# A change to a kernel

A Trainium2 kernel in raw Bass. Each change is traced through the code before it is run; then its result is given, and at the end why.

## The inputs

From the reference program:

~~~python
D_MODEL = 2048
BATCH = 1
SEQ = 256
DEPTH = 1
CHUNK = 64
EPS = 1e-5
SSD_EXPAND = 2
SSD_D_INNER = SSD_EXPAND * D_MODEL
SSD_HEAD_DIM = 64
SSD_HEADS = SSD_D_INNER // SSD_HEAD_DIM
SSD_GROUPS = 8
SSD_HEADS_PER_GROUP = SSD_HEADS // SSD_GROUPS
SSD_STATE = 128
SSD_CONV = 4
SSD_CONV_DIM = SSD_D_INNER + 2 * SSD_GROUPS * SSD_STATE
MLA_HEADS = 16
MLA_Q_RANK = 512
MLA_KV_RANK = 512
MLA_NOPE = 128
MLA_ROPE = 64
MLA_V = 128
MLA_QK = MLA_NOPE + MLA_ROPE
ROPE_THETA = 10000.0
Q_BLOCK = 128
N_BRANCH = 2
PEER_HEADS = 8
PEER_N_KEYS = 128
PEER_EXPERTS = PEER_N_KEYS * PEER_N_KEYS
PEER_TOPK = 16
PEER_D_KEY = 256
PEER_HALF = PEER_D_KEY // 2
PEER_TOKEN_BLOCK = 128
DEEPNORM_ALPHA = (2 * DEPTH) ** 0.25
DEEPNORM_BETA = (8 * DEPTH) ** -0.25
IN_WIDTHS = (SSD_D_INNER, SSD_CONV_DIM, SSD_HEADS, MLA_Q_RANK, MLA_KV_RANK, MLA_ROPE, N_BRANCH * D_MODEL)
IN_DIM = sum(IN_WIDTHS)
IN_OFFSETS = tuple(int(v) for v in np.cumsum(IN_WIDTHS)[:-1])
~~~

The reference program's inputs, by name, type and shape:

~~~text
x: float32 [1, 256, 2048]
c: float32 [1, 2048]
positions: int32 [1, 256]
w_ada: float32 [1, 2048, 12288]
b_ada: float32 [1, 12288]
w_in: float32 [1, 2048, 15488]
b_gate: float32 [1, 4096]
conv_w: float32 [1, 4, 6144]
conv_b: float32 [1, 6144]
dt_bias: float32 [1, 64]
A_log: float32 [1, 64]
D_skip: float32 [1, 64]
ssd_norm_w: float32 [1, 4096]
w_ssd_out: float32 [1, 4096, 2048]
q_norm_w: float32 [1, 512]
w_uq: float32 [1, 512, 3072]
kv_norm_w: float32 [1, 512]
w_ukv: float32 [1, 512, 4096]
w_mla_out: float32 [1, 2048, 2048]
w_mix_out: float32 [1, 2048, 2048]
ln1_g: float32 [1, 2048]
ln1_b: float32 [1, 2048]
peer_w_q: float32 [1, 2048, 2048]
peer_keys_1: float32 [1, 128, 128]
peer_keys_2: float32 [1, 128, 128]
peer_u: float32 [1, 16384, 2048]
peer_v: float32 [1, 16384, 2048]
ln2_g: float32 [1, 2048]
ln2_b: float32 [1, 2048]
~~~

## The kernel

This version passes the check below. Parts that the changes do not touch are left out, as marked.

~~~python
import math
from contextlib import ExitStack
import numpy as np
import concourse.bass as bass
from concourse import mybir
F32 = mybir.dt.float32
F32R = mybir.dt.float32r
U32 = mybir.dt.uint32
I32 = mybir.dt.int32
ALU = mybir.AluOpType
ACT = mybir.ActivationFunctionType
AX_X = mybir.AxisListType.X
ds = bass.ds
P = 128
D = 2048
SEQ = 256
BLK = SEQ // P
DC = D // P
EPS = 1e-5
SSD_IN = 2 * D
HEADS = 64
HD = 64
GROUPS = 8
HG = HEADS // GROUPS
CONV_DIM = SSD_IN + 2 * GROUPS * P
CT = CONV_DIM // P
MLA_HEADS = 16
RANK = 512
RC = RANK // P
NOPE, ROPE, MV = 128, 64, 128
PEER_HEADS, KEYS, TOPK = 8, 128, 16
ALPHA = 2 ** 0.25
SCALE = (NOPE + ROPE) ** -0.5
W = 512
SBUF_START = 16384 - 32
QH, KVH = NOPE + ROPE, NOPE + MV
COL_Z = 0
COL_X = SSD_IN
COL_B = COL_X + SSD_IN
COL_C = COL_B + GROUPS * P
COL_DT = SSD_IN + CONV_DIM
COL_QA = COL_DT + HEADS
COL_KVA = COL_QA + RANK
COL_KR = COL_KVA + RANK
COL_G = COL_KR + ROPE
COL_END = COL_G + 2 * D
S_Z, S_X, S_LOW, S_G = 0, 8, 16, 18
C_ID, C_UP, C_ST, C_ONE, C_MK, C_MQ, C_IOTA, C_FREQ = 0, 128, 256, 384, 512, 768, 896, 912
C_EPS = 944
C_ALL = 945
COLS_T1, COLS_T2 = 120, 248
PC_CW = (0, 48, COLS_T1, COLS_T1 + 48)
PC_C, PC_QN, PC_KVN = 96, 112, 116
PC_NW, PC_CB, PC_BG, PC_ADA = COLS_T1 + 96, COLS_T2, COLS_T2 + 48, COLS_T2 + 80
COLS_ALL = 360
U_LOW = 0
U_ATT, N_ATT = 10, 8
U_MLA, N_MLA = 42, 8
U_SSD, N_SSD = 58, 20
U_G0, N_G0 = 138, 8
U_SO, N_SO = 154, 16
U_MIX, N_MIX = 186, 8
U_WQ, N_WQ = 202, 8
U_END = 218
ADA1, ADA_MLA, ADA_SSD, ADA_ALL = 8, 4, 8, 16
QUARTERS, ADA_V = 4, 7
def constants():
    c = np.zeros((P, C_ALL), np.float32)
    r = np.arange(P)
    c[:, C_ID:C_ID + P] = np.eye(P)
    c[:, C_UP:C_UP + P] = r[:, None] <= r[None, :]
    c[:, C_ST:C_ST + P] = r[:, None] > r[None, :]
    c[:, C_ONE:C_ONE + P] = 1.0
    c[0, C_MK + 192:C_MK + 256] = -1e30
    c[0, C_MQ:C_MQ + 64] = 1.0
    c[:, C_IOTA:C_IOTA + TOPK] = np.arange(TOPK)
    c[:, C_FREQ:C_FREQ + 32] = (10000.0 ** (-np.arange(0, ROPE, 2) / ROPE)).astype(np.float32)
    c[:, C_EPS] = EPS
    return c
class Steps:
    def __init__(self, eng, sem):
        self.eng, self.sem, self.n, self.trips = eng, sem, 0, 0
    def step(self, ins):
        self.n += 1
        ins.then_inc(self.sem, 1)
    def wait(self, but=0):
        self.eng.wait_ge(self.sem, self.trips + self.n - but)
    def link(self, ins):
        self.step(ins)
        self.wait()
    def enter(self, i, per, first=0):
        self.trips, self.per, self.at = i * per - first * per, per, self.n
    def leave(self, count):
        assert self.n - self.at == self.per, (self.n - self.at, self.per)
        self.n, self.trips = self.at + self.per * count, 0
def build(nc, a, out, stop="all"):
    ctx = ExitStack()
    with ctx:
        KB = 1024
        def at(name, offset, shape, dt=F32):
            return nc.alloc_sbuf_tensor_at(name, shape, dt, offset=SBUF_START + int(offset))
        small = [160]
        def sm(name, shape, dt=F32):
            t = at(name, small[0], shape, dt)
            small[0] += (4 * int(np.prod(shape[1:])) + 31) // 32 * 32
            assert small[0] <= 14 * KB, (name, small[0])
            return t
        def sem(name):
            return ctx.enter_context(nc.semaphore(name))
        con = sm("con", [P, C_ALL])
        cols = sm("cols", [P, COLS_ALL])
        csil = sm("csil", [P, DC])
# ... lines 113 to 122 left out
        keysT = sm("keysT", [P, 2, KEYS])
# ... lines 124 to 126 left out
        ident = con[:, C_ID:C_ID + P]
# ... lines 128 to 138 left out
        x_in = at("x_in", 126 * KB, [P, BLK, D])
# ... lines 140 to 147 left out
        mx_hi = at("mx_hi", 126 * KB, [P, DC, SEQ], F32R)
        mx_lo = at("mx_lo", 142 * KB, [P, DC, SEQ], F32R)
        h2_hi = at("h2_hi", 126 * KB, [P, DC, SEQ], F32R)
        h2_lo = at("h2_lo", 142 * KB, [P, DC, SEQ], F32R)
        ada_in = at("ada_in", 174 * KB, [P, 4, 4, W])
        ada1_acc = at("ada1_acc", 110 * KB, [P, 2, 2 * W])
        ada2_in = at("ada2_in", 190 * KB, [P, 4, 2, W])
        adarow = at("adarow", 206 * KB, [1, W])
        rows = at("rows", 158 * KB, [P, 3, P])
        krows = at("krows", 160 * KB, [P, 2, KEYS])
        posi = at("posi", 161 * KB, [P, BLK], I32)
        posf = at("posf", 161 * KB + 32, [P, BLK])
        ang = at("ang", 161 * KB + 64, [P, BLK, 32])
# ... lines 161 to 201 left out
        ROWS = 8
# ... lines 203 to 228 left out
        ps = ctx.enter_context(nc.psum_tensor("ps", [P, 2, 2, W], F32))
        aux = ctx.enter_context(nc.psum_tensor("aux", [P, 4, W], F32))
        auxf = aux[:, :, :].rearrange("p b n -> p (b n)")
        psf = ps[:, :, :, :].rearrange("p a b n -> p (a b n)")
        raw_full = [sem(f"raw_full{j}") for j in range(4)]
        hi_ready = sem("hi_ready")
        lo_ready = sem("lo_ready")
        pe_used = sem("pe_used")
        params_in = sem("params_in")
        x_loaded = sem("x_loaded")
        ada_full = [sem(f"ada_full{j}") for j in range(4)]
        ada_used = sem("ada_used")
        ada_pe_used = sem("ada_pe_used")
        acc_ready = sem("acc_ready")
        acc_summed = sem("acc_summed")
        ada2_full = [sem(f"ada2_full{j}") for j in range(4)]
        ada2_used = sem("ada2_used")
# ... lines 246 to 251 left out
        rows_turned = sem("rows_turned")
        cols_ready = sem("cols_ready")
        c_hi_ready = sem("c_hi_ready")
        c_ready = sem("c_ready")
# ... lines 256 to 354 left out
        probe_done = sem("probe_done")
        def unit(name, u, kcs=4):
            return a[name][ds(u * P, P), :].rearrange("p (kc n) -> p kc n", kc=kcs)
        ada_rows = nc.dram_tensor("ada_rows", (1, ADA_ALL * W), F32, kind="Internal").ap()
        order = ["setup", "low", "att", "mla", "ssd", "g0", "so", "mix", "h2", "wq", "all"]
        upto = order.index(stop)
        def on(phase):
            return order.index(phase) <= upto
        last_unit = {"setup": U_LOW, "low": U_ATT, "att": U_MLA, "mla": U_SSD, "ssd": U_G0, "g0": U_SO,
                     "so": U_MIX, "mix": U_WQ, "h2": U_WQ, "wq": U_END, "all": U_END}[stop]
        def full_count(base, j, i, per):
            return 16 * ((base + j) // 4 + 1) + i * (16 * (per // 4))
        PE_ROWS = tuple(TOPK + e for e in (3, 7, 11, 15))
        NPE, NDVE = len(PE_ROWS), 2 * TOPK - len(PE_ROWS)
        def rows_done(r, pe):
            n = r // (2 * TOPK) * NPE + sum(x <= r % (2 * TOPK) for x in PE_ROWS)
            return n if pe else r + 1 - n
        block = ctx.enter_context(nc.Block())
        @block.sync
        def _(sp_):
            def load(base, j, i, per, src):
                n = base + j
                sp_.wait_ge(lo_ready, i * per + (n + 1))
                sp_.sem_inc(held, 1)
                kcs, width = src.shape[1:]
                dst = raw[:, n % 4, :, 0:width] if kcs == 4 else \
                    raw[:, n % 4].rearrange("p a b -> p (a b)")[:, 0:kcs * width].rearrange(
                        "p (kc n) -> p kc n", kc=kcs)
                sp_.dma_start(dst, src).then_inc(raw_full[n % 4], 16)
            def small_in(dst, src):
                sp_.dma_start(dst, src).then_inc(params_in, 16)
            small_in(con[:, :], a["consts"])
            for b in range(BLK):
                sp_.dma_start(x_in[:, b, :], a["x"][0, b * P:(b + 1) * P, :]).then_inc(x_loaded, 16)
            def ada1_chunk(q, j):
                n = 8 * q + j
                if n >= 4:
                    q0, j0 = divmod(n - 4, 8)
                    if j0 < ADA_V:
                        sp_.wait_ge(ada_used, q0 * ADA_V + j0 + 1)
                    else:
                        sp_.wait_ge(ada_pe_used, q0 * (8 - ADA_V) + j0 - ADA_V + 1)
                sp_.dma_start(ada_in[:, n % 4], unit("p_ada1", n)).then_inc(ada_full[n % 4], 16)
            for q in range(QUARTERS):
                for j in range(8):
                    ada1_chunk(q, j)
                    if q and j == 0:
                        for s in range(2):
                            load(U_LOW, 2 * (q - 1) + s, 0, 0, unit("p_in", S_LOW * 4 + 4 * s + q - 1))
            if on("low"):
                for s in range(2):
                    load(U_LOW, 6 + s, 0, 0, unit("p_in", S_LOW * 4 + 4 * s + 3))
                for k in range(2):
# ... lines 408 to 448 left out
            if on("all"):
                for b in range(BLK):
                    sp_.wait_ge(fin_ready, b + 1)
                    sp_.dma_start(out[0, b * P:(b + 1) * P, :], fin[:, :]).then_inc(out_done, 16)
                sp_.wait_ge(out_done, 16 * BLK)
        @block.tensor
        def _(pe):
            mm = nc.tensor.matmul
            def wait_unit(base, j, i, per):
                pe.wait_ge(lo_ready, i * per + (base + j + 5))
# ... lines 459 to 490 left out
            def slab_tiles(buf):
                return [(ps[:, buf, t // 2, (t % 2) * SEQ:(t % 2) * SEQ + SEQ], t * P, t % 2 == 0) for t in range(4)]
            pe.sem_inc(pe_used, 2)
            pe.sem_inc(row_used_pe, NPE)
            pe.sem_inc(diff_done, 2)
            pe.sem_inc(acc_summed, 2)
            pe.wait_ge(params_in, 16 * 18)
            for j, (first, n) in enumerate(((0, COLS_T1), (COLS_T1, P), (COLS_T2, COLS_ALL - COLS_T2))):
                last = nc.tensor.transpose(aux[:, 0, first:first + n], rows[0:n, j, :], ident[0:n, 0:n])
            last.then_inc(rows_turned, 1)
            for j in range(2):
                last = nc.tensor.transpose(aux[:, 1, j * P:j * P + P], krows[:, j, :], ident)
            last.then_inc(rows_turned, 1)
            ada_sum = aux[:, 3, :]
            def ada1_rest(q):
                for j in range(ADA_V, 8):
                    n = 8 * q + j
                    pe.wait_ge(ada_full[n % 4], 16 * (n // 4 + 1))
                    for kc in range(2):
                        for t in range(8):
                            c = t * P
                            last = mm(ada_sum[:, 8 * q + t:8 * q + t + 1],
                                      ada_in[:, n % 4].rearrange("p a b -> p (a b)")[:, 2 * W * kc + c:2 * W * kc + c + P],
                                      csil[:, 2 * j + kc:2 * j + kc + 1], start=(j == ADA_V and kc == 0 and t == 0),
                                      stop=False, skip_group_check=True)
                    last.then_inc(ada_pe_used, 1)
            def ada1_sums(q):
                pe.wait_ge(acc_ready, q + 1)
                for t in range(8):
                    last = mm(ada_sum[:, 8 * q + t:8 * q + t + 1], ada1_acc[:, q % 2, t * P:t * P + P],
                              con[:, C_ONE:C_ONE + 1], start=False, stop=True, skip_group_check=True)
                last.then_inc(acc_summed, 1)
            pe.wait_ge(x_normed, BLK)
            pe.wait_ge(cols_ready, 2)
            for r in range(4):
                if r >= 2:
                    pe.wait_ge(xT_ready, r - 1)
                for k in range(4):
                    for b in range(BLK):
                        last = nc.tensor.transpose(
                            ps[:, r % 2, k // 2, (k % 2) * SEQ + b * P:(k % 2) * SEQ + b * P + P],
                            x_in[:, b, (4 * r + k) * P:(4 * r + k) * P + P], ident)
                last.then_inc(x_turned, 1)
            pe.wait_ge(c_ready, 1)
            ada1_rest(0)
            ada1_sums(0)
            def sum_slab(bank, k, slab):
                pe.wait_ge(acc_ready, QUARTERS + 1 + slab)
                mm(bank[0:1, :], con[:, C_ONE:C_ONE + 1], acc[:, k, :], start=True, stop=True).then_inc(acc_summed, 1)
            if on("low"):
                def turn_cn(s):
                    pe.wait_ge(cn_ready, s + 1)
                    for t in range(RC):
                        for b in range(BLK):
                            last = nc.tensor.transpose(
                                aux[:, 2 * s + t // 2, (t % 2) * SEQ + b * P:(t % 2) * SEQ + b * P + P],
                                cn[:, b, t * P:t * P + P], ident)
                    last.then_inc(cn_turned, 1)
# ... lines 549 to 572 left out
            if on("att"):
                pe.wait_ge(cn_split, 2)
                pe.wait_ge(kpe_read, 1)
                with pe.Fori(0, 4) as i:
# ... lines 577 to 638 left out
                    for h in range(4):
                        pe.wait_ge(pT_v if h % 2 else pT_a, i * 2 + (h // 2 + 1))
                        v0, v1 = (vt[:, b, h * MV:h * MV + MV] for b in range(BLK))
                        mm(aux[:, h, 0:P], v0, pT[:, h, 0:P], start=True, stop=True)
# ... lines 643 to 665 left out
                        def log_decays(ks):
                            for k in ks:
                                pe.wait_ge(rad_ready, grp * 4 + (k + 1))
                                if k >= 2:
                                    pe.wait_ge(decay_exp, grp * 4 + (k - 1))
                                mm(aux[:, 3 - k % 2, :], strict, rad[:, k % 2, :, :].rearrange("p h l -> p (h l)"),
                                   start=True, stop=True).then_inc(diff_done, 1)
# ... lines 673 to 710 left out
                def turn_y(number):
                    pe.wait_ge(ytok_ready, number)
                    for t in range(4):
                        for b in range(BLK):
                            last = nc.tensor.transpose(
                                aux[:, t // 2, (t % 2) * SEQ + b * P:(t % 2) * SEQ + b * P + P],
                                yg[:, b, t * P:t * P + P], ident)
                    last.then_inc(yt_turned, 1)
# ... lines 719 to 748 left out
                def scores(s):
                    pe.wait_ge(qT_a, s + 1)
                    pe.wait_ge(qT_v, s + 1)
                    if s >= 2:
                        pe.wait_ge(score_a, s - 1)
                        pe.wait_ge(score_v, s - 1)
                    for b in range(BLK):
                        for t in range(4):
                            last = mm(aux[:, 2 * (s % 2) + b, t * KEYS:t * KEYS + KEYS],
                                      qT[:, 4 * s + t, b * P:b * P + P], keysT[:, t % 2, :], start=True, stop=True)
                    last.then_inc(score_done, 1)
# ... lines 760 to 790 left out
        def _(act):
            F = nc.scalar.activation
            S = Steps(act, act_step)
            def hi(base, j, i, per, cols_=W):
                n = base + j
                act.wait_ge(raw_full[n % 4], full_count(base, j, i, per))
                act.wait_ge(pe_used, i * per + (n + 1))
                F(whi[:, n % 2, :, 0:cols_], raw[:, n % 4, :, 0:cols_], ACT.Copy).then_inc(hi_ready, 1)
            def hi_flat(base, j, i, per, count):
                n = base + j
                act.wait_ge(raw_full[n % 4], full_count(base, j, i, per))
                act.wait_ge(pe_used, i * per + (n + 1))
                F(whi[:, n % 2].rearrange("p a b -> p (a b)")[:, 0:count],
                  raw[:, n % 4].rearrange("p a b -> p (a b)")[:, 0:count], ACT.Copy).then_inc(hi_ready, 1)
            def slab_done(base, j, i, per):
                act.wait_ge(pe_used, i * per + (base + j + 3))
            def root(dst, src, scale):
                F(dst, src, ACT.Sqrt, bias=con[:, C_EPS:C_EPS + 1], scale=scale).then_inc(std_ready, 1)
            def norm_root(number, b=0):
                act.wait_ge(var_ready, number)
                root(st[:, 46 + 4 * b:47 + 4 * b], st[:, 45 + 4 * b:46 + 4 * b], 1.0)
            def small_in(dst, src):
                nc.scalar.dma_start(dst, src).then_inc(params_in, 16)
            def rowsof(ap, first, n):
                return ap.rearrange("a (r p) -> (a r) p", p=P)[first:first + n, :]
            small_in(rows[PC_C:PC_C + DC, 0, :], rowsof(a["c"], 0, DC))
            for j in range(4):
                small_in(rows[48 * (j % 2):48 * (j % 2) + 48, j // 2, :], rowsof(a["conv_w"][0], j * CT, CT))
            small_in(rows[PC_QN:PC_QN + RC, 0, :], rowsof(a["q_norm_w"], 0, RC))
            small_in(rows[PC_KVN:PC_KVN + RC, 0, :], rowsof(a["kv_norm_w"], 0, RC))
            small_in(rows[96:96 + 2 * DC, 1, :], rowsof(a["ssd_norm_w"], 0, 2 * DC))
            small_in(rows[0:CT, 2, :], rowsof(a["conv_b"], 0, CT))
# ... lines 823 to 825 left out
            small_in(krows[:, 1, :], a["peer_keys_2"][0])
            with nc.allow_non_contiguous_dma(reason="256 positions, one for each token"):
                small_in(posi[:, :], a["positions"].rearrange("b (t p) -> p (b t)", p=P))
            small_in(dtb[:, :], a["dt_bias"].broadcast_to([P, HEADS]))
            small_in(anegA[:, :], a["A_log"].broadcast_to([P, HEADS]))
            small_in(dskip[:, :], a["D_skip"].broadcast_to([P, HEADS]))
            act.wait_ge(cols_ready, 1)
            F(csil[:, :], cols[:, PC_C:PC_C + DC], ACT.Silu).then_inc(c_ready, 1)
            act.wait_ge(params_in, 16 * 18)
            F(anegA[:, :], anegA[:, :], ACT.Exp).then_inc(neg_a, 1)
            for b in range(BLK):
                norm_root(b + 1)
            for r in range(4):
                act.wait_ge(x_turned, r + 1)
                F(xnT[:, 4 * r:4 * r + 4, :].rearrange("p k t -> p (k t)"),
# ... lines 841 to 846 left out
            if on("low"):
                def sumsq(s):
                    for b in range(BLK):
                        if s or b:
                            act.wait_ge(sumsq_ready, 2 * s + b)
                        F(junk[:, :], ps[:, s, b, :], ACT.Square, accum_out=st[:, 32 + 2 * s + b:33 + 2 * s + b])\
                            .then_inc(sumsq_ready, 1)
                    act.wait_ge(sumsq_ready, 2 * s + 2)
                    root(st[:, 36 + 2 * s:38 + 2 * s], st[:, 32 + 2 * s:34 + 2 * s], 1.0 / RANK)
                def split_cn(s, norm_col, dst):
                    act.wait_ge(cn_turned, s + 1)
                    for t in range(RC):
                        F(dst[:, t, :], auxf[:, 1024 * s + t * SEQ:1024 * s + (t + 1) * SEQ], ACT.Copy,
                          scale=cols[:, norm_col + t:norm_col + t + 1]).then_inc(cn_hi_ready, 1)
                slab_done(U_LOW, 6, 0, 0)
                sumsq(0)
# ... lines 863 to 884 left out
            def ada2_bias(slab):
                act.wait_ge(row_stored, slab * 16 + 16)
                nc.scalar.dma_start(adarow[:, :], a["b_ada"][:, ds(slab * W + ADA1 * W, W)]).then_inc(bias_in, 16)
            def ada2_store(slab):
                act.wait_ge(row_ready, slab + 2)
                nc.scalar.dma_start(ada_rows[:, ds(slab * W, W)], adarow[:, :]).then_inc(row_stored, 16)
            if on("att"):
                with act.Fori(0, 4) as i:
# ... lines 893 to 925 left out
                    act.wait_ge(pv_done, i + 1)
                    F(oT[:, ds(i * 4, 4), :], aux[:, :, 0:SEQ], ACT.Copy).then_inc(o_read, 1)
                    ada2_store(i)
            if on("mla"):
# ... lines 930 to 935 left out
                with act.Fori(0, 2) as i:
                    for s in range(2):
# ... lines 938 to 941 left out
                        ada2_store(i * 2 + (ADA_MLA + s))
            def store_y(number, tile):
                act.wait_ge(yt_turned, number)
                for t in range(4):
                    last = F(yT[:, ds(tile + t, 1), :].rearrange("p a t -> p (a t)"),
                             auxf[:, t * SEQ:(t + 1) * SEQ], ACT.Copy, scale=cols[:, ds(tile + (PC_NW + t), 1)])
                last.then_inc(yt_stored, 1)
            if on("ssd"):
                def ssd_pair(i, first):
                    for g in range(2):
                        u = 10 * g
                        grp = i * 2 + g
                        def decays(ks):
                            for k in ks:
                                act.wait_ge(diff_done, grp * 4 + (k + 3))
                                F(mt[:, k // 2, 4 * (k % 2):4 * (k % 2) + 4, :].rearrange("p h l -> p (h l)"),
                                  aux[:, 3 - k % 2, :], ACT.Exp).then_inc(decay_exp, 1)
# ... lines 959 to 980 left out
                        slab_done(U_SSD, u + 9, i, N_SSD)
                        F(zs[:, :, :], ps[:, 1 - g, :, :], ACT.Silu).then_inc(z_silu, 1)
                        act.wait_ge(yg_ready, grp + 1)
                        for b in range(BLK):
# ... lines 985 to 1041 left out
                def score_out(s):
                    act.wait_ge(score_done, s + 1)
                    F(score[:, 2 * s:2 * s + 2, :].rearrange("p h k -> p (h k)"), aux[:, 2 * (s % 2), :], ACT.Copy)\
                        .then_inc(score_a, 1)
# ... lines 1046 to 1059 left out
                    def gate(n_expr, k):
                        act.wait_ge(top_ready, n_expr)
                        F(gex[:, k, :], tval[:, k, :], ACT.Exp, bias=ngm[:, k:k + 1], accum_out=gsum[:, k:k + 1])\
                            .then_inc(gate_exp, 1)
                    if b == 0:
                        gate(1, 0)
                    def pair(i, last_one):
                        for k in range(2):
                            act.wait_ge(row_used, i * (2 * NDVE) + (ROWS + (PEER_HEADS * b + k) * NDVE + TOPK))
                            F(gel[:, k, :], dots[:, k, :], ACT.Gelu).then_inc(gelu_ready, 1)
                            if not (last_one and k == 1):
                                gate(i * 2 + (PEER_HEADS * b + k + 2), 1 - k)
# ... lines 1072 to 1077 left out
        def _(dve):
            V = nc.vector
            S = Steps(dve, dve_step)
            link = S.link
            def lo(base, j, i, per, cols_=W):
                n = base + j
                dve.wait_ge(hi_ready, i * per + (n + 1))
                V.tensor_tensor(wlo[:, n % 2, :, 0:cols_], raw[:, n % 4, :, 0:cols_],
                                whi[:, n % 2, :, 0:cols_].bitcast(F32), ALU.subtract).then_inc(lo_ready, 1)
            def lo_flat(base, j, i, per, count):
                n = base + j
                dve.wait_ge(hi_ready, i * per + (n + 1))
                flat = lambda w: w.rearrange("p a b -> p (a b)")[:, 0:count]
                V.tensor_tensor(flat(wlo[:, n % 2]), flat(raw[:, n % 4]), flat(whi[:, n % 2]).bitcast(F32),
                                ALU.subtract).then_inc(lo_ready, 1)
            def slab_done(base, j, i, per):
                dve.wait_ge(pe_used, i * per + (base + j + 3))
            def rsqrt(cols_, number):
                dve.wait_ge(std_ready, number)
                link(V.reciprocal(cols_, cols_))
            def stats(src, b=0):
                for k in range(4):
                    S.step(V.bn_stats(bn[:, b, k, :], src[:, k * W:(k + 1) * W]))
            def moments(b=0):
                S.wait()
                V.bn_aggr(st[:, 44 + 4 * b:46 + 4 * b], bn[:, b].rearrange("p a b -> p (a b)")).then_inc(var_ready, 1)
            def normalise(dst, src, number):
                stats(src)
                moments()
                rsqrt(st[:, 46:47], number)
                return V.tensor_scalar(dst, src, st[:, 44:45], st[:, 46:47], ALU.subtract, ALU.mult)
            dve.sem_inc(lo_ready, 4)
            dve.sem_inc(ada2_used, 4)
            dve.sem_inc(ada3_used, 2)
            dve.sem_inc(row_ready, 1)
            dve.sem_inc(row_used, ROWS)
            dve.wait_ge(rows_turned, 1)
            V.tensor_copy(cols[:, :], aux[:, 0, 0:COLS_ALL]).then_inc(cols_ready, 1)
            dve.wait_ge(rows_turned, 2)
            V.tensor_copy(keysT[:, :, :].rearrange("p a b -> p (a b)"), aux[:, 1, 0:2 * KEYS]).then_inc(cols_ready, 1)
            def ada_rows_in(acc_, tile, k0, count, used=None):
                for kc in range(count):
                    k = k0 + kc
                    if k == 0:
                        last = V.tensor_scalar(acc_, tile[:, kc, :], csil[:, k:k + 1], None, ALU.mult)
                    else:
                        last = V.scalar_tensor_tensor(acc_, tile[:, kc, :], csil[:, k:k + 1], acc_, ALU.mult, ALU.add)
                    if k < DC - 1:
                        link(last)
                return last
            def ada1_chunks(q, first, end):
                if first == 0:
                    dve.wait_ge(acc_summed, q + 1)
                for j in range(first, end):
                    n = 8 * q + j
                    dve.wait_ge(ada_full[n % 4], 16 * (n // 4 + 1))
                    tile = ada_in[:, n % 4].rearrange("p a b -> p (a b)")
                    acc_ = ada1_acc[:, q % 2, :]
                    for kc in range(2):
                        k = 2 * j + kc
                        src = tile[:, 2 * W * kc:2 * W * kc + 2 * W]
                        if k == 0:
                            last = V.tensor_scalar(acc_, src, csil[:, k:k + 1], None, ALU.mult)
                        else:
                            last = V.scalar_tensor_tensor(acc_, src, csil[:, k:k + 1], acc_, ALU.mult, ALU.add)
                        if kc == 0:
                            link(last)
                    if j < ADA_V - 1:
                        last.then_inc(ada_used, 1)
                        dve.wait_ge(ada_used, q * ADA_V + j + 1)
                    else:
                        last.then_inc(acc_ready, 1)
                        dve.wait_ge(acc_ready, q + 1)
                        dve.sem_inc(ada_used, 1)
            def h_quarter(q):
                dve.wait_ge(acc_summed, q + 3)
                link(V.tensor_tensor(adacol[:, 4 * q:4 * q + 4], aux[:, 3, 8 * q:8 * q + 4],
                                     cols[:, PC_ADA + 4 * q:PC_ADA + 4 * q + 4], ALU.add))
                link(V.scalar_tensor_tensor(adacol[:, DC + 4 * q:DC + 4 * q + 4], aux[:, 3, 8 * q + 4:8 * q + 8], 1.0,
                                            cols[:, PC_ADA + DC + 4 * q:PC_ADA + DC + 4 * q + 4], ALU.add, ALU.add))
                dve.wait_ge(xT_ready, q + 1)
                for k in range(4 * q, 4 * q + 4):
                    last = V.tensor_scalar(xnT[:, k, :], xnT[:, k, :], adacol[:, DC + k:DC + k + 1],
                                           adacol[:, k:k + 1], ALU.mult, ALU.add)
                    S.step(last) if k % 4 < 3 else last.then_inc(h_full, 1)
                dve.wait_ge(h_hi_ready, q + 1)
                V.tensor_tensor(h_lo[:, 4 * q:4 * q + 4, :], xnT[:, 4 * q:4 * q + 4, :],
                                h_hi[:, 4 * q:4 * q + 4, :].bitcast(F32), ALU.subtract).then_inc(h_ready, 1)
                for s in range(2):
                    lo(U_LOW, 2 * q + s, 0, 0)
            dve.wait_ge(x_loaded, 16 * BLK)
            for b in range(BLK):
                normalise(x_in[:, b, :], x_in[:, b, :], b + 1).then_inc(x_normed, 1)
            dve.wait_ge(c_ready, 1)
            ada1_chunks(0, 0, ADA_V)
            for q in range(1, QUARTERS):
                ada1_chunks(q, 0, 3)
                h_quarter(q - 1)
                ada1_chunks(q, 3, ADA_V)
            h_quarter(QUARTERS - 1)
            V.memset(kpeT[64:P, 0, :], 0.0).then_inc(kpe_zero, 1)
# ... lines 1179 to 1186 left out
            for k in range(2):
# ... lines 1188 to 1196 left out
                last = V.tensor_scalar(angs[:, k], angs[:, k], -3.1415925, None, ALU.max)
                S.step(last) if k == 0 else last.then_inc(angles_ready, 1)
            def ada2(slab, q, in_ssd=False):
                if q == 0:
                    dve.wait_ge(acc_summed, slab + (QUARTERS + 2))
                for e in range(2):
                    j = 2 * q + e
# ... lines 1204 to 1208 left out
                    if j == 7:
                        last.then_inc(acc_ready, 1)
                        dve.wait_ge(acc_ready, slab + (QUARTERS + 1))
                    dve.sem_inc(ada3_used if in_ssd else ada2_used, 1)
            def ada2_row(bank, slab):
                dve.wait_ge(bias_in, slab * 16 + 16)
                dve.wait_ge(acc_summed, slab + (QUARTERS + 3))
                V.tensor_tensor(adarow[:, :], bank[0:1, :], adarow[:, :], ALU.add).then_inc(row_ready, 1)
            if on("low"):
                def rms(s):
                    rsqrt(st[:, 36 + 2 * s:38 + 2 * s], s + 3)
                    if s:
                        dve.wait_ge(cn_turned, s)
                    for b in range(BLK):
                        last = V.tensor_scalar(cn[:, b, :], ps[:, s, b, :], st[:, 36 + 2 * s + b:37 + 2 * s + b],
                                               None, ALU.mult)
                        S.step(last) if b == 0 else last.then_inc(cn_ready, 1)
                def split_cn(s, norm_col, dst_hi, dst_lo):
                    for t in range(RC):
                        dve.wait_ge(cn_hi_ready, RC * s + (t | 1) + 1)
                        last = V.scalar_tensor_tensor(
                            dst_lo[:, t, :], auxf[:, 1024 * s + t * SEQ:1024 * s + (t + 1) * SEQ],
                            cols[:, norm_col + t:norm_col + t + 1], dst_hi[:, t, :].bitcast(F32),
                            ALU.mult, ALU.subtract)
                        S.step(last) if t < RC - 1 else last.then_inc(cn_split, 1)
                slab_done(U_LOW, 6, 0, 0)
                rms(0)
# ... lines 1236 to 1253 left out
                for e in range(2):
                    S.step(V.tensor_tensor(kpe2[:, :, e, 0:32], krt[:, :, 0:32], krs[:, :, 32:64], ALU.subtract))
                    last = V.tensor_tensor(kpe2[:, :, e, 32:64], krs[:, :, 0:32], krt[:, :, 32:64], ALU.add)
                    S.step(last) if e == 0 else last.then_inc(kpe_ready, 1)
                dve.wait_ge(sp_e, 1)
                s0, s1, s2, s3, s4, s5 = (t[:, :, :] for t in sp)
# ... lines 1260 to 1341 left out
            if on("ssd"):
                SSD_STEPS = 25 + DC - 1
# ... lines 1344 to 1354 left out
                        def conv(tiles):
                            for dst, src, tile in tiles:
                                S.step(V.tensor_scalar(dst, src, cols[:, ds(tile + PC_CW[3], 1)],
                                                       cols[:, ds(tile + PC_CB, 1)], ALU.mult, ALU.add))
                            for j in (2, 1, 0):
                                s = 3 - j
                                for t, (dst, src, tile) in enumerate(tiles):
                                    S.wait(len(tiles) - 1 - (t if j == 0 else 0))
                                    last = V.scalar_tensor_tensor(dst[:, s:SEQ], src[:, 0:SEQ - s],
                                                                  cols[:, ds(tile + PC_CW[j], 1)], dst[:, s:SEQ],
                                                                  ALU.mult, ALU.add)
                                    S.step(last) if j else last.then_inc(conv_done, 1)
# ... lines 1367 to 1485 left out
            if on("wq"):
                NEG = -3.0e38
                iota = con[:, C_IOTA:C_IOTA + TOPK]
                def top16(vals, idx, src, work):
                    dve.sem_inc(held, 1)
                    link(V.max(vals[:, 0:8], src))
                    dve.sem_inc(held, 1)
                    link(V.max_index(idx[:, 0:8], vals[:, 0:8], src))
                    dve.sem_inc(held, 1)
                    link(V.match_replace(work, vals[:, 0:8], src, NEG))
                    dve.sem_inc(held, 1)
                    link(V.max(vals[:, 8:16], work))
                    dve.sem_inc(held, 1)
                    link(V.max_index(idx[:, 8:16], vals[:, 8:16], work))
                def top_sides(head):
                    link(V.tensor_copy(scur[:, :, :].rearrange("p a b -> p (a b)"),
                                       score[:, ds(head, 1), :].rearrange("p a b -> p (a b)")))
                    for s in range(2):
                        top16(sval[:, s, :], sidx[:, s, :], scur[:, s, :], swork[:, s, :])
                def top_pairs(k):
                    link(V.tensor_copy(sidf[:, :, :], sidx[:, :, :]))
                    link(V.tensor_tensor(cand[:, :, :], sval[:, 0, :].unsqueeze(2).broadcast_to([P, TOPK, TOPK]),
                                         sval[:, 1, :].unsqueeze(1).broadcast_to([P, TOPK, TOPK]), ALU.add))
                    top16(tval[:, k, :], tpos, cand[:, :, :].rearrange("p a b -> p (a b)"), cwork[:, :])
# ... lines 1510 to 1522 left out
                def use_row(r0, e, n_trip):
                    r = r0 + e
                    dve.wait_ge(row_full[r % ROWS], n_trip * (16 * 4 * TOPK // ROWS) + 16 * (r // ROWS + 1))
                    return rrow[:, r % ROWS, :]
                def score_out(s):
                    dve.wait_ge(score_done, s + 1)
                    h0 = PEER_HEADS + 2 * s
                    V.tensor_copy(score[:, h0:h0 + 2, :].rearrange("p h k -> p (h k)"), aux[:, 2 * (s % 2) + 1, :])\
                        .then_inc(score_v, 1)
# ... lines 1532 to 1605 left out
        def _(pool):
            G = nc.gpsimd
            S = Steps(pool, pool_step)
            def ada2(slab, q, in_ssd=False):
                for e in range(2):
                    j = 2 * q + e
                    if in_ssd:
                        pool.wait_ge(ada3_used, (slab - ADA_SSD) * 8 + (j + 1))
                    else:
                        pool.wait_ge(ada2_used, slab * 8 + (j + 1))
                    G.dma_start(ada2_in[:, 2 + e if in_ssd else j % 4],
                                unit("p_ada", slab * 4 + q)[:, 2 * e:2 * e + 2, :])\
                        .then_inc(ada3_full[e] if in_ssd else ada2_full[j % 4], 16)
            if on("att"):
                pool.wait_ge(lo_ready, 4 + 7)
                with pool.Fori(0, 8 if on("mla") else 4) as i:
                    for q in range(4):
                        ada2(i, q)
            if on("ssd"):
                pool.wait_ge(ada2_used, 4 + 8 * ADA_SSD)
                pool.wait_ge(decay_ready, 1)
                pool.wait_ge(params_in, 16 * 18)
                pool.wait_ge(pe_used, U_SSD + 2)
                with pool.Fori(0, 4) as i:
                    S.enter(i, 4)
                    for g in range(2):
                        grp = i * 2 + g
                        ada2(grp + ADA_SSD, 0, True)
                        hd = i * 2 * HG + g * HG
                        for k in range(4):
                            if k == 2:
                                ada2(grp + ADA_SSD, 1, True)
                            pool.wait_ge(diff_done, grp * 4 + (k + 1))
                            G.tensor_tensor(rad[:, k % 2, :, :], upper.unsqueeze(1).broadcast_to([P, 4, P]),
                                            adt[:, k // 2, ds(hd + 4 * (k % 2), 4)].unsqueeze(2).broadcast_to([P, 4, P]),
                                            ALU.mult).then_inc(rad_ready, 1)
                        ada2(grp + ADA_SSD, 2, True)
                        pool.wait_ge(xt_ready, grp + 1)
                        v3 = lambda t: t.rearrange("p (h d) -> p h d", d=HD)
                        per_head = lambda t: t.unsqueeze(2).broadcast_to([P, HG, HD])
# ... lines 1646 to 1658 left out
            if on("mix"):
                pool.wait_ge(pe_used, U_SO + 2)
                pool.wait_ge(row_stored, 16 * (ADA_ALL + 1))
                for k in range(4):
                    G.dma_start(adabc[:, k, :], ada_rows[:, k * D:(k + 1) * D].broadcast_to([P, D]))\
                        .then_inc(ada_in_ready, 16)
                pool.wait_ge(premix_ready, 8)
                for b in range(BLK):
                    G.dma_start(x1[:, b, :], a["x"][0, b * P:(b + 1) * P, :]).then_inc(res_in, 16)
                for k, n in enumerate(("ln1_g", "ln1_b")):
                    G.dma_start(ln1[:, k, :], a[n].broadcast_to([P, D])).then_inc(res_in, 16)
            if on("h2"):
                pool.wait_ge(ada_in_ready, 16 * 4)
                G.tensor_scalar(scale2, scale2, 1.0, None, ALU.add).then_inc(scale_plus, 1)
            if on("all"):
                pool.wait_ge(h2_ready, BLK)
                for k, n in enumerate(("ln2_g", "ln2_b")):
                    G.dma_start(ln2[:, k, :], a[n].broadcast_to([P, D])).then_inc(ln2_in, 16)
                for b in range(BLK):
                    base = b * PEER_HEADS * 2 * TOPK
                    def pair(i):
                        for k in range(2):
                            pool.wait_ge(expert_ready, i * 2 + (PEER_HEADS * b + k + 1))
                            for s, table in enumerate(("peer_u", "peer_v")):
                                for e in range(TOPK):
                                    r = base + (2 * k + s) * TOPK + e
                                    if b == 0 and r in (0, 1):
                                        pool.wait_ge(lo_ready, U_END + 3 + r)
                                    if b == 0 and r == 4:
                                        pool.wait_ge(pe_used, U_END + 2)
                                    x = (r - ROWS) % (2 * TOPK)
                                    if x in PE_ROWS:
                                        pool.wait_ge(row_used_pe, i * (2 * NPE) + (NPE + rows_done(r - ROWS, True)))
                                    else:
                                        pool.wait_ge(row_used, i * (2 * NDVE) + (ROWS + rows_done(r - ROWS, False)))
                                    pool.sem_inc(held, 1)
                                    G.indirect_dma_start(
# ... lines 1696 to 1701 left out
INPUTS = ("x", "c", "positions", "b_ada", "b_gate", "conv_w", "conv_b", "dt_bias", "A_log", "D_skip",
          "ssd_norm_w", "q_norm_w", "kv_norm_w", "ln1_g", "ln1_b", "peer_keys_1", "peer_keys_2",
          "peer_u", "peer_v", "ln2_g", "ln2_b")
def packed(w, width=W, kcs=4):
    k, n = w.shape
    w = w.reshape(k // (kcs * P), kcs, P, n // width, width).transpose(3, 0, 2, 1, 4)
    return np.ascontiguousarray(w).reshape(-1, kcs * width)
def weights(inputs):
    w = {n: np.asarray(inputs[n])[0] for n in ("w_ada", "w_in", "w_uq", "w_ukv", "w_ssd_out", "w_mla_out",
                                               "w_mix_out", "peer_w_q")}
    w_in = w["w_in"]
    wide = np.concatenate([w_in[:, COL_Z:COL_B], w_in[:, COL_QA:COL_KR], w_in[:, COL_G:COL_END]], axis=1)
    narrow = np.concatenate([w_in[:, COL_DT:COL_QA], w_in[:, COL_KR:COL_G]], axis=1)
    first = w["w_ada"][:, :2 * D].reshape(D, 2, QUARTERS, W).transpose(0, 2, 1, 3).reshape(D, 2 * D)
    return {"p_ada1": packed(first, 2 * W, 2), "p_ada": packed(w["w_ada"][:, 2 * D:]), "p_in": packed(wide), "p_bc": packed(w_in[:, COL_B:COL_DT], P, DC),
            "p_dk": packed(narrow, 64, DC), "p_uq": packed(w["w_uq"], 2 * QH), "p_ukv": packed(w["w_ukv"], 2 * KVH),
            "p_so": packed(w["w_ssd_out"]), "p_mo": packed(w["w_mla_out"]), "p_mix": packed(w["w_mix_out"]),
            "p_pq": packed(w["peer_w_q"])}
def kernel(**inputs):
# ... lines 1721 to 1725 left out
    for name, x in laid.items():
        arrays[f"in_{name}"] = x
        aps[name] = nc.dram_tensor(f"in_{name}", x.shape, mybir.dt.from_np(x.dtype), kind="ExternalInput").ap()
    out = nc.dram_tensor("out", (1, SEQ, D), F32, kind="ExternalOutput").ap()
# ... lines 1730 to 1733 left out
~~~

## The check

Each version is built for the chip and then run in the instruction-level simulator with its race detector on. The run must end, and the outputs must be finite and agree with the reference within bounds. A version can fail by a data race, a semaphore race, a deadlock, NaN or inf, wrong values, a read of memory that it has not written, or a refusal by the build. The simulator fills memory that was never written with NaN and refuses most reads of bytes that still belong to an earlier tile.

## Change 1, to the kernel above

~~~diff
--- before.py
+++ after.py
@@ -63,7 +63,7 @@
 U_WQ, N_WQ = 202, 8
 U_END = 218
 ADA1, ADA_MLA, ADA_SSD, ADA_ALL = 8, 4, 8, 16
-QUARTERS, ADA_V = 4, 7
+QUARTERS, ADA_V, ADA_BUFS = 4, 7, 5
 def constants():
     c = np.zeros((P, C_ALL), np.float32)
     r = np.arange(P)
@@ -151,6 +151,11 @@
         h2_lo = at("h2_lo", 142 * KB, [P, DC, SEQ], F32R)
         ada_in = at("ada_in", 174 * KB, [P, 4, 4, W])
         ada1_acc = at("ada1_acc", 110 * KB, [P, 2, 2 * W])
+        ada_in4 = at("ada_in4", 118 * KB, [P, 4, W])
+        crow = at("crow", 157 * KB, [DC, P])
+        def ada1_in(n):
+            t = ada_in4[:, :, :] if n % ADA_BUFS == 4 else ada_in[:, n % ADA_BUFS]
+            return t.rearrange("p a b -> p (a b)")
         ada2_in = at("ada2_in", 190 * KB, [P, 4, 2, W])
         adarow = at("adarow", 206 * KB, [1, W])
         rows = at("rows", 158 * KB, [P, 3, P])
@@ -236,7 +241,10 @@
         pe_used = sem("pe_used")
         params_in = sem("params_in")
         x_loaded = sem("x_loaded")
-        ada_full = [sem(f"ada_full{j}") for j in range(4)]
+        ada_full = [sem(f"ada_full{j}") for j in range(ADA_BUFS)]
+        con_in = sem("con_in")
+        c_in = sem("c_in")
+        c_turned = sem("c_turned")
         ada_used = sem("ada_used")
         ada_pe_used = sem("ada_pe_used")
         acc_ready = sem("acc_ready")
@@ -381,23 +389,22 @@
                     raw[:, n % 4].rearrange("p a b -> p (a b)")[:, 0:kcs * width].rearrange(
                         "p (kc n) -> p kc n", kc=kcs)
                 sp_.dma_start(dst, src).then_inc(raw_full[n % 4], 16)
-            def small_in(dst, src):
-                sp_.dma_start(dst, src).then_inc(params_in, 16)
-            small_in(con[:, :], a["consts"])
-            for b in range(BLK):
-                sp_.dma_start(x_in[:, b, :], a["x"][0, b * P:(b + 1) * P, :]).then_inc(x_loaded, 16)
+            sp_.dma_start(con[:, :], a["consts"]).then_inc(con_in, 16)
             def ada1_chunk(q, j):
                 n = 8 * q + j
-                if n >= 4:
-                    q0, j0 = divmod(n - 4, 8)
+                if n >= ADA_BUFS:
+                    q0, j0 = divmod(n - ADA_BUFS, 8)
                     if j0 < ADA_V:
                         sp_.wait_ge(ada_used, q0 * ADA_V + j0 + 1)
                     else:
                         sp_.wait_ge(ada_pe_used, q0 * (8 - ADA_V) + j0 - ADA_V + 1)
-                sp_.dma_start(ada_in[:, n % 4], unit("p_ada1", n)).then_inc(ada_full[n % 4], 16)
+                sp_.dma_start(ada1_in(n), a["p_ada1"][ds(n * P, P), :]).then_inc(ada_full[n % ADA_BUFS], 16)
             for q in range(QUARTERS):
                 for j in range(8):
                     ada1_chunk(q, j)
+                    if q == 0 and j == ADA_BUFS - 1:
+                        for b in range(BLK):
+                            sp_.dma_start(x_in[:, b, :], a["x"][0, b * P:(b + 1) * P, :]).then_inc(x_loaded, 16)
                     if q and j == 0:
                         for s in range(2):
                             load(U_LOW, 2 * (q - 1) + s, 0, 0, unit("p_in", S_LOW * 4 + 4 * s + q - 1))
@@ -494,7 +501,10 @@
             pe.sem_inc(row_used_pe, NPE)
             pe.sem_inc(diff_done, 2)
             pe.sem_inc(acc_summed, 2)
-            pe.wait_ge(params_in, 16 * 18)
+            pe.wait_ge(con_in, 16)
+            pe.wait_ge(c_in, 16)
+            nc.tensor.transpose(aux[:, 2, 0:DC], crow[:, :], ident[0:DC, 0:DC]).then_inc(c_turned, 1)
+            pe.wait_ge(params_in, 16 * 17)
             for j, (first, n) in enumerate(((0, COLS_T1), (COLS_T1, P), (COLS_T2, COLS_ALL - COLS_T2))):
                 last = nc.tensor.transpose(aux[:, 0, first:first + n], rows[0:n, j, :], ident[0:n, 0:n])
             last.then_inc(rows_turned, 1)
@@ -505,12 +515,12 @@
             def ada1_rest(q):
                 for j in range(ADA_V, 8):
                     n = 8 * q + j
-                    pe.wait_ge(ada_full[n % 4], 16 * (n // 4 + 1))
+                    pe.wait_ge(ada_full[n % ADA_BUFS], 16 * (n // ADA_BUFS + 1))
                     for kc in range(2):
                         for t in range(8):
                             c = t * P
                             last = mm(ada_sum[:, 8 * q + t:8 * q + t + 1],
-                                      ada_in[:, n % 4].rearrange("p a b -> p (a b)")[:, 2 * W * kc + c:2 * W * kc + c + P],
+                                      ada1_in(n)[:, 2 * W * kc + c:2 * W * kc + c + P],
                                       csil[:, 2 * j + kc:2 * j + kc + 1], start=(j == ADA_V and kc == 0 and t == 0),
                                       stop=False, skip_group_check=True)
                     last.then_inc(ada_pe_used, 1)
@@ -520,6 +530,9 @@
                     last = mm(ada_sum[:, 8 * q + t:8 * q + t + 1], ada1_acc[:, q % 2, t * P:t * P + P],
                               con[:, C_ONE:C_ONE + 1], start=False, stop=True, skip_group_check=True)
                 last.then_inc(acc_summed, 1)
+            pe.wait_ge(c_ready, 1)
+            ada1_rest(0)
+            ada1_sums(0)
             pe.wait_ge(x_normed, BLK)
             pe.wait_ge(cols_ready, 2)
             for r in range(4):
@@ -531,9 +544,6 @@
                             ps[:, r % 2, k // 2, (k % 2) * SEQ + b * P:(k % 2) * SEQ + b * P + P],
                             x_in[:, b, (4 * r + k) * P:(4 * r + k) * P + P], ident)
                 last.then_inc(x_turned, 1)
-            pe.wait_ge(c_ready, 1)
-            ada1_rest(0)
-            ada1_sums(0)
             def sum_slab(bank, k, slab):
                 pe.wait_ge(acc_ready, QUARTERS + 1 + slab)
                 mm(bank[0:1, :], con[:, C_ONE:C_ONE + 1], acc[:, k, :], start=True, stop=True).then_inc(acc_summed, 1)
@@ -813,6 +823,7 @@
                 nc.scalar.dma_start(dst, src).then_inc(params_in, 16)
             def rowsof(ap, first, n):
                 return ap.rearrange("a (r p) -> (a r) p", p=P)[first:first + n, :]
+            nc.scalar.dma_start(crow[:, :], rowsof(a["c"], 0, DC)).then_inc(c_in, 16)
             small_in(rows[PC_C:PC_C + DC, 0, :], rowsof(a["c"], 0, DC))
             for j in range(4):
                 small_in(rows[48 * (j % 2):48 * (j % 2) + 48, j // 2, :], rowsof(a["conv_w"][0], j * CT, CT))
@@ -829,9 +840,9 @@
             small_in(dtb[:, :], a["dt_bias"].broadcast_to([P, HEADS]))
             small_in(anegA[:, :], a["A_log"].broadcast_to([P, HEADS]))
             small_in(dskip[:, :], a["D_skip"].broadcast_to([P, HEADS]))
-            act.wait_ge(cols_ready, 1)
-            F(csil[:, :], cols[:, PC_C:PC_C + DC], ACT.Silu).then_inc(c_ready, 1)
-            act.wait_ge(params_in, 16 * 18)
+            act.wait_ge(c_turned, 1)
+            F(csil[:, :], aux[:, 2, 0:DC], ACT.Silu).then_inc(c_ready, 1)
+            act.wait_ge(params_in, 16 * 17)
             F(anegA[:, :], anegA[:, :], ACT.Exp).then_inc(neg_a, 1)
             for b in range(BLK):
                 norm_root(b + 1)
@@ -1111,10 +1122,6 @@
             dve.sem_inc(ada3_used, 2)
             dve.sem_inc(row_ready, 1)
             dve.sem_inc(row_used, ROWS)
-            dve.wait_ge(rows_turned, 1)
-            V.tensor_copy(cols[:, :], aux[:, 0, 0:COLS_ALL]).then_inc(cols_ready, 1)
-            dve.wait_ge(rows_turned, 2)
-            V.tensor_copy(keysT[:, :, :].rearrange("p a b -> p (a b)"), aux[:, 1, 0:2 * KEYS]).then_inc(cols_ready, 1)
             def ada_rows_in(acc_, tile, k0, count, used=None):
                 for kc in range(count):
                     k = k0 + kc
@@ -1130,8 +1137,8 @@
                     dve.wait_ge(acc_summed, q + 1)
                 for j in range(first, end):
                     n = 8 * q + j
-                    dve.wait_ge(ada_full[n % 4], 16 * (n // 4 + 1))
-                    tile = ada_in[:, n % 4].rearrange("p a b -> p (a b)")
+                    dve.wait_ge(ada_full[n % ADA_BUFS], 16 * (n // ADA_BUFS + 1))
+                    tile = ada1_in(n)
                     acc_ = ada1_acc[:, q % 2, :]
                     for kc in range(2):
                         k = 2 * j + kc
@@ -1165,11 +1172,15 @@
                                 h_hi[:, 4 * q:4 * q + 4, :].bitcast(F32), ALU.subtract).then_inc(h_ready, 1)
                 for s in range(2):
                     lo(U_LOW, 2 * q + s, 0, 0)
+            dve.wait_ge(c_ready, 1)
+            ada1_chunks(0, 0, ADA_V)
+            dve.wait_ge(rows_turned, 1)
+            V.tensor_copy(cols[:, :], aux[:, 0, 0:COLS_ALL]).then_inc(cols_ready, 1)
+            dve.wait_ge(rows_turned, 2)
+            V.tensor_copy(keysT[:, :, :].rearrange("p a b -> p (a b)"), aux[:, 1, 0:2 * KEYS]).then_inc(cols_ready, 1)
             dve.wait_ge(x_loaded, 16 * BLK)
             for b in range(BLK):
                 normalise(x_in[:, b, :], x_in[:, b, :], b + 1).then_inc(x_normed, 1)
-            dve.wait_ge(c_ready, 1)
-            ada1_chunks(0, 0, ADA_V)
             for q in range(1, QUARTERS):
                 ada1_chunks(q, 0, 3)
                 h_quarter(q - 1)
@@ -1624,7 +1635,7 @@
             if on("ssd"):
                 pool.wait_ge(ada2_used, 4 + 8 * ADA_SSD)
                 pool.wait_ge(decay_ready, 1)
-                pool.wait_ge(params_in, 16 * 18)
+                pool.wait_ge(params_in, 16 * 17)
                 pool.wait_ge(pe_used, U_SSD + 2)
                 with pool.Fori(0, 4) as i:
                     S.enter(i, 4)
~~~

### Trace

1. Hunks, in order.
 - Constants: `ADA_BUFS` = 5.
 - SBUF: new `ada_in4` at 118 KB, `crow` at 157 KB, helper `ada1_in`.
 - Semaphores: `ada_full` has five entries; `con_in`, `c_in`, `c_turned` are new.
 - Sync: `con` counts on `con_in`; chunk reuse distance becomes 5; `x_in` loads follow chunk 4.
 - PE: `crow` is transposed into `aux` bank 2; `params_in` falls to 17; `ada1_rest` uses mod 5; `ada1_rest(0)` and `ada1_sums(0)` move before the x transposes.
 - ACT: a `crow` load; `csil` comes from PSUM; `params_in` 17.
 - DVE: copies into `cols` and `keysT` move after quarter 0's chunks, and those chunks move before `normalise`.
 - Pool: `params_in` 17.

2. Is 17 the right count? ACT's printed `small_in` calls are: c 1, conv_w 4, q_norm, kv_norm, ssd_norm and conv_b (9 so far), then keys_2, positions, dt_bias, A_log, D_skip (14). The passing code needed 18 in total. Sync gave one (`con`), so ACT gives 17 and the omitted lines hold three. `crow` counts on `c_in`, not here. All three printed waits now say 17. Hidden lines might wait on `params_in` too; the printed ones agree.

3. Who still sees `con` loaded? PE waits `con_in` itself before using `ident`. ACT's `root` reads `con[:, C_EPS...]`. It now gets there through `act.wait_ge(c_turned, 1)`, incremented by a PE transpose that follows `pe.wait_ge(con_in, 16)`. Pool's `upper` is read after `pe_used`, `decay_ready` and `diff_done`, all downstream of PE. DVE's `iota` comes far later. Each is ordered.

4. Spaces. `ada_in` is 4·4·512·4 = 32 KB, 174 to 206. `ada1_acc` is 8 KB, 110 to 118. `ada_in4` is 4·512·4 = 8 KB, 118 to 126, and `x_in` starts at 126. `crow` takes 512 bytes at 157 KB; `rows` starts at 158 KB. No printed early buffer overlaps either. `mx_lo` and `h2_lo` (142 to 158) cover `crow` but are late. Tensors in the omitted lines 128 to 201 cannot be placed from what is printed, and whether one is live in 118 to 126 during the first four quarters is not shown.

5. The c path. `crow` is `[16, 128]`, and `transpose(aux[:, 2, 0:DC], crow, ident[0:DC, 0:DC])` gives 128 x 16, matching `csil`. It is row r = c[128r..], the same column order as rows 96 to 111 gave in `cols[:, 96:112]`. The DMA writes under `crow`, and PE waits `c_in` for 16. ACT may read PSUM as fp32, and `c_turned` orders it. Does a PE write hit bank 2 while ACT reads? Next PE writes go to banks 0 and 1, and then PE waits `c_ready`, incremented by that very read. The Trainium skill says collisions are per bank and quadrant, so banks 0 and 1 beside a read of bank 2 are clean.

6. Ring of five, by hand.
 - Chunks 0 to 4 go out without a wait.
 - n=5: `divmod(0,8)`, `ada_used` >= 1. n=7 (slot 2): j0=2, `ada_used` >= 3.
 - n=8: j0=3, >= 4. n=11: j0=6, >= 7.
 - n=12: `divmod(7,8)` = (0,7), the PE branch, `ada_pe_used` >= 1. Chunk 7 lay in slot 2, and 12%5 = 2.
 - n=13: (1,0), `ada_used` >= 8.
 - n=31: (3,2), >= 24; 31%5 = 1, as is 26%5.
 Counts: chunk 12 is waited for at 16·(12//5+1) = 48, the third arrival in slot 2 (2, 7, 12). Chunk 31 is at 16·7 = 112: chunks 1, 6, ..., 31 are seven. Each refill follows a consumer that waited for the previous full count, so two DMAs never share one semaphore in flight.

7. Shapes. `a["p_ada1"][ds(n * P, P), :]` is 128 x 2048, since `packed(first, 2 * W, 2)` has rows of 2·1024. `ada1_in(n)` flattens `[P, 4, W]` to 2048. PE slices at 1024·kc + c, as before. These agree.

8. Can the new order deadlock? PE now blocks at `c_ready`, then on chunk 7, then on `acc_ready` >= 1, before any transpose of x. `c_ready` needs only `c_turned`. DVE starts chunk 0 on `c_ready` and `acc_summed` >= 1 (2 were given). Chunk 7 needs `ada_used` >= 3 from DVE. None needs x. DVE then waits `rows_turned`, issued by PE before its `c_ready` wait. `normalise` needs ACT's root, which waits for `c_turned` and `params_in` first. `x_in` is issued after chunk 4, behind no wait. PE then gets `x_normed` and `cols_ready` 2. Sync at q=3, j=0 loads unit 4 with `lo_ready` >= 5, coming from `h_quarter(0)`, which DVE runs before `ada1_chunks(1, 3, ADA_V)`. No cycle.

9. `cols` on DVE. Formerly `c_ready` implied `cols` was complete; now it does not, and `h_quarter(0)` waits `acc_summed` >= 3, which PE may reach without `cols_ready`. Is the read of `cols[:, PC_ADA...]` unordered with the copy on the same engine? Between them come `normalise` and its `link(V.reciprocal(...))`, a DVE wait on later instructions' completion. The VectorE queue is strict FIFO by the Trainium skill's PSUM page. The copy also feeds `x_turned` through PE's `cols_ready` wait, thence ACT's `xT_ready`, though that wait comes after the first read. The reciprocal's wait closes it, granted completion in order; `h_full`, incremented only on the fourth `xnT` write, leans on that same order.

10. PSUM banks after the move. DVE reads `aux` banks 0 and 1 while PE writes `ada_sum` in bank 3. PE's next writes after that are in `ps`, after `cols_ready`. Reuse of banks 0 to 2 by `turn_cn` is later. `ada1_rest(0)` has `start` on its first matmul, and `ada1_sums(0)` adds after it on PE, so the written-bits work as before. `h_quarter(0)` reads bank 3 after the sums; quarter 1's PE calls are in omitted lines, their order unchanged by the diff.

11. The overlap of `ada_in` slots 2 and 3 with `ada2_in` (190 to 206). Pool waits `lo_ready` 11, meaning seven `lo` results, the seventh inside `h_quarter(3)`. That call waits `acc_summed` >= 6, after PE's read of chunk 31 and all DVE chunks. Ordered with mod 5 too. Four semaphores are added; the total is not countable.

12. Weighing: no fault is found in the printed lines. The riskiest new access is the DMA into `ada_in4` at 118 to 126 KB, bounded by `ada1_acc` below and `x_in` above, its reuse closed by the `ada_used` waits; a hidden tensor there is the remaining doubt. The forecast is a pass.

Verdict before the run: it passes the check (chance of passing: 82 in 100).

### Result

The version passed the check. It also gave the right result on a Trainium2 chip.

## Why change 1 passed

A near version failed with a semaphore race:

~~~text
SemaphoreRace: PE (I-1311) waits for semaphore $107 params_in >= 16, which can be met by SP (I-170) (incremented it to 16) and also by Activation (I-7602) (incremented it to 64): on hardware the wait may pass after either.
~~~

From that version to this one:

~~~diff
--- before.py
+++ after.py
@@ -243,4 +243,5 @@
         x_loaded = sem("x_loaded")
         ada_full = [sem(f"ada_full{j}") for j in range(ADA_BUFS)]
+        con_in = sem("con_in")
         c_in = sem("c_in")
         c_turned = sem("c_turned")
@@ -389,7 +390,5 @@
                         "p (kc n) -> p kc n", kc=kcs)
                 sp_.dma_start(dst, src).then_inc(raw_full[n % 4], 16)
-            def small_in(dst, src):
-                sp_.dma_start(dst, src).then_inc(params_in, 16)
-            small_in(con[:, :], a["consts"])
+            sp_.dma_start(con[:, :], a["consts"]).then_inc(con_in, 16)
             def ada1_chunk(q, j):
                 n = 8 * q + j
@@ -503,5 +502,5 @@
             pe.sem_inc(diff_done, 2)
             pe.sem_inc(acc_summed, 2)
-            pe.wait_ge(params_in, 16)
+            pe.wait_ge(con_in, 16)
             pe.wait_ge(c_in, 16)
             nc.tensor.transpose(aux[:, 2, 0:DC], crow[:, :], ident[0:DC, 0:DC]).then_inc(c_turned, 1)
@@ -826,5 +825,5 @@
                 return ap.rearrange("a (r p) -> (a r) p", p=P)[first:first + n, :]
             nc.scalar.dma_start(crow[:, :], rowsof(a["c"], 0, DC)).then_inc(c_in, 16)
-            nc.scalar.dma_start(rows[PC_C:PC_C + DC, 0, :], rowsof(a["c"], 0, DC)).then_inc(c_in, 16)
+            small_in(rows[PC_C:PC_C + DC, 0, :], rowsof(a["c"], 0, DC))
             for j in range(4):
                 small_in(rows[48 * (j % 2):48 * (j % 2) + 48, j // 2, :], rowsof(a["conv_w"][0], j * CT, CT))
~~~

The easiest place to break was the early start of `csil`. PE needs only `con` and `crow` for its first transpose, while up to 17 other small loads are in flight. Two lines give each needed load its own semaphore: `sp_.dma_start(con[:, :], a["consts"]).then_inc(con_in, 16)` and the `crow` load with `.then_inc(c_in, 16)`. Each has one producer, so `pe.wait_ge(con_in, 16)` and `pe.wait_ge(c_in, 16)` can be met in one way only.

The near version counted `con` on `params_in` and waited `pe.wait_ge(params_in, 16)`. The message says SP (I-170) or Activation (I-7602) could meet that wait, so PE could pass before `ident` had landed. The message gives the rule: a partial count on a semaphore shared by loads that nothing orders does not say which load arrived. The DMA page of the Trainium skill agrees, since two DMAs in flight can fill one count together.

The near version also put the `rows` copy of `c` on `c_in`, so `c_in` >= 16 likely had the same fault; the message does not name it. `small_in(rows[PC_C:PC_C + DC, 0, :], ...)` removes it and makes ACT's total 17. The waits at `16 * 17` need every increment, so they stay sound. The kernel before change 1 waited for all 18.

The trace in hindsight. The forecast was right. Steps 2, 3 and 5 carry the deciding facts: `con` counts on `con_in`, `crow` on `c_in`, and 14 printed `small_in` calls plus three omitted ones make 17. None of them asks whether a threshold of 16 has a single producer; step 6 asks that only for the `ada_full` ring, so the real risk is closed only in part. The passing run settles in the simulator the doubts about `ada_in4` at 118 KB, hidden `params_in` waits and the semaphore total; the correct chip run agrees. Step 4's free space, step 9's route through `xT_ready` and step 10's quarter 1 order rested on left-out lines. Step 9's same-engine order for `cols` was accepted by the detector.

To carry over. When one load must be waited for earlier than the rest of its group, check that its semaphore has no other producer able to meet the threshold, and recount the group's total for the remaining waits.
